# A change to a kernel

A Trainium2 kernel in raw Bass. Each change is traced through the code before it is run; then its result is given, and at the end why.

## The inputs

From the reference program:

~~~python
D_MODEL = 1024
BATCH = 1
SEQ = 256
DEPTH = 2
HEAD_DIM = 64
NSA_HEADS = 8
NSA_GROUPS = 2
NSA_HPG = NSA_HEADS // NSA_GROUPS
CMP_LEN = 32
CMP_STRIDE = 16
CMP_HIDDEN = 256
SEL_BLK = 64
N_SEL = 16
WINDOW = 512
DSA_HEADS = 8
DSA_KV_RANK = 128
IDX_HEADS = 8
IDX_DIM = 64
DSA_TOPK = 256
DIFF_HEADS = 8
DIFF_DIM = 64
D_FF = 4 * D_MODEL
NUM_BUCKETS = 32
MAX_DISTANCE = 128
REL_HEADS = NSA_HEADS + DSA_HEADS
QBLK = 128
N_EVEN = (DEPTH + 1) // 2
N_ODD = DEPTH // 2
ALPHA = (2 * DEPTH) ** 0.25
BETA = (8 * DEPTH) ** -0.25
NEG_INF = -1e30
BIG = 1e9
EPS = 1e-5
NSA_Q = NSA_HEADS * HEAD_DIM
NSA_KV = 2 * NSA_GROUPS * HEAD_DIM
NSA_GATE = NSA_HEADS * 3
DSA_Q = DSA_HEADS * HEAD_DIM
EVEN_SIZES = (NSA_Q, NSA_KV, NSA_KV, NSA_KV, NSA_GATE, DSA_Q, DSA_KV_RANK, IDX_HEADS * IDX_DIM, IDX_DIM, IDX_HEADS)
EVEN_IN = sum(EVEN_SIZES)
EVEN_OUT = NSA_Q + DSA_HEADS * HEAD_DIM
ODD_IN = 3 * DIFF_HEADS * 2 * DIFF_DIM
ODD_OUT = DIFF_HEADS * 2 * DIFF_DIM
DEPTH_2 = 1
CONV_W = 5
def setup_inputs(seed=0):
    out = dict(first_inputs(seed))
    for name, value in second_inputs(seed + 1).items():
        if name != "x":
            out[name + "_2"] = value
    return out
def setup_inputs(seed=0):
    import zlib
    import numpy as np
    out = dict(_drawn_inputs(seed))
    spreads = {}
    factors = {'nsa_pe_k': 19.988,
     'dsa_kv_norm': 8.0,
     'diff_subln': 8.0,
     'dn_out_norm_2': 11.687,
     'q_norm_2': 27.356,
     'k_norm_2': 27.284,
     'norm_mix_post_2': 3.6,
     'norm_mlp_pre_2': 13.642,
     'norm_mlp_post_2': 51.804}
    for name, (base, spread) in spreads.items():
        noise = np.random.default_rng([zlib.crc32(name.encode()), seed]).standard_normal(out[name].shape)
        drawn = base * np.exp(spread * noise) if base else spread * noise
        out[name] = __import__('jax').numpy.asarray(drawn.astype(out[name].dtype))
    for name, factor in factors.items():
        out[name] = (out[name] * factor).astype(out[name].dtype)
    return out
~~~

## The kernel

This version passes the check below. Parts that the changes do not touch are left out, as marked.

~~~python
import math
from contextlib import ExitStack
from functools import partial
import numpy as np
import concourse.bass as bass
from concourse import mybir
F32 = mybir.dt.float32
F32R = mybir.dt.float32r
ALU = mybir.AluOpType
ACT = mybir.ActivationFunctionType
AX_X = mybir.AxisListType.X
ROOTS = "natural_log_exp_and_others"
# ... lines 13 to 18 left out
META = 16
# ... lines 20 to 27 left out
CMP_LEN, CMP_STRIDE = 32, 16
# ... lines 29 to 57 left out
    at = np.where(dist >= 0, t5_bucket(dist), NUM_BUCKETS)
# ... lines 59 to 113 left out
    def at(self, *name):
        return self.told.get(name, (None, 1)) if self.counting else self.told[name]
# ... lines 116 to 127 left out
    def at(self, name, times=1):
        return self.sems.get(name), 16 * times
# ... lines 130 to 158 left out
        self.at, self.top = 0, 0
# ... lines 160 to 213 left out
        at, n = at_n
        w = w[:, at * n:at * n + n, :]
    return np.ascontiguousarray(w).reshape(P, -1)
def program(nc, I, out):
    ctx = ExitStack()
    with ctx:
        mem = Memory(nc)
        pe, act, vec, pool = (Signal(nc, ctx, n) for n in ("tensor", "scalar", "vector", "gpsimd"))
# ... lines 222 to 227 left out
        eps6 = mem.take("eps6", 1)
# ... lines 229 to 320 left out
        after = late_at + (6 + 2 * LEVELS) * P
# ... lines 322 to 329 left out
        OUT2 = IN2 + 11
        MLP2 = OUT2 + 4
# ... lines 332 to 348 left out
        LOADS = [
# ... lines 350 to 357 left out
            *w(IN2, IN2 + 1, IN2 + 2), *raw_("ba"), *w(*range(IN2 + 3, OUT2 + 4)), *w(*range(MLP2, MLP2 + 2 * N_UP))]
# ... lines 359 to 390 left out
        def low_made(c):
            return vec.at("low", c)
        def ring_free(item):
            if item[0] == "w":
                return low_made(item[1])
# ... lines 396 to 403 left out
        def lower_weights(e, c):
            high, low = weights(c)
            e.wait_ge(*act.at("high", c))
            e.tensor_tensor(low, in_ring(("w", c)), high.bitcast(F32), ALU.subtract).then_inc(*vec.up("low", c))
# ... lines 408 to 445 left out
        def rsqrt(e, dst, src, scale, eps, *told):
            n = src.shape[0]
            e.activation(dst, src, ACT.Ln, bias=eps[0:n, 0:1], scale=scale).then_inc(*act.up())
            e.wait_ge(*act.now())
            e.activation(dst, dst, ACT.Exp, scale=-0.5).then_inc(*act.up(*told))
# ... lines 451 to 535 left out
        def project(e, c, dst, n=2):
            e.wait_ge(*low_made(c))
# ... lines 538 to 672 left out
        def ev_scalar(e):
# ... lines 674 to 696 left out
            rsqrt(e, stats[:, 0, 4:6], stats[:, 0, 0:2], 1.0 / P, eps5, "ckv_root")
# ... lines 698 to 774 left out
        def ev_vector(e):
# ... lines 776 to 778 left out
            e.memset(eps6, 1e-6).then_inc(*vec.up("ones"))
# ... lines 780 to 805 left out
            lower_weights(e, 0)
            lower_weights(e, 1)
# ... lines 808 to 825 left out
            lower_weights(e, 2)
# ... lines 827 to 831 left out
            for j in range(8):
# ... lines 833 to 841 left out
                if j == 4:
                    lower_weights(e, 3)
            ada_put(e, 0, 5)
            lower_weights(e, 4)
# ... lines 846 to 848 left out
            lower_weights(e, 5)
# ... lines 850 to 855 left out
            lower_weights(e, 6)
            lower_weights(e, 7)
# ... lines 858 to 892 left out
        def ev_gpsimd(e):
# ... lines 894 to 911 left out
            first = (2 * P - 1 - (P + CMP_LEN - 1)) // CMP_STRIDE + 1
            e.wait_ge(*pool.at("bc_blank"))
            e.wait_ge(*landed.at("bias", 2))
            e.tensor_copy(bc[:, 0:8, 0:first], bias[:, 0:8, P + CMP_LEN - 1::CMP_STRIDE]).then_inc(*pool.up())
# ... lines 916 to 977 left out
        def out_multiply(e, tag, c, src, t, first, last):
            w_ = weights(c)
            for kk, (h_, l_) in enumerate(src):
                for half in range(2):
                    cs = half_cols(half)
                    m = split_mm(e, ps.of((tag, t, half))[:, :], (h_[:, tok(t)], l_[:, tok(t)]),
                                 (w_[0][:, kk, cs], w_[1][:, kk, cs]), first and kk == 0, last and kk == KW - 1)
            return m
        def out_step(e, tag, c, src, first):
            e.wait_ge(*low_made(c))
            for t in range(QT):
                m = out_multiply(e, tag, c, src, t, first, False)
# ... lines 990 to 996 left out
        def out_tail(e, tag, cs, srcs, second=None, whole=True):
            e.wait_ge(*low_made(cs[0]))
            if whole:
                out_multiply(e, tag, cs[0], srcs[0], 0, False, False)
            for t in range(QT):
                for half, name in enumerate(("out_half", "out")):
# ... lines 1003 to 1006 left out
                    if t == 0 and half == 0:
                        e.wait_ge(*low_made(cs[1]))
# ... lines 1009 to 1049 left out
        def attention_tensor(e):
            for d in range(8):
# ... lines 1052 to 1058 left out
                elif d < 3:
                    if d == 1:
                        e.wait_ge(*low_made(7))
# ... lines 1062 to 1184 left out
        def attention_vector(e):
# ... lines 1186 to 1213 left out
            for u in range(len(NSA)):
# ... lines 1215 to 1228 left out
                if u == 11:
                    lower_weights(e, EV_OUT)
# ... lines 1231 to 1248 left out
            lower_weights(e, EV_OUT + 1)
            for step in range(2, 8 + 4):
# ... lines 1251 to 1262 left out
                if step in (3, 8):
                    lower_weights(e, EV_OUT + 2 + step // 8)
# ... lines 1265 to 1268 left out
            lower_weights(e, MLP0)
# ... lines 1270 to 1307 left out
        def feature_high(e, by, tag, t, i, dst, halves_, at, rows=P):
# ... lines 1309 to 1311 left out
        def feature_low(e, tag, t, i, dst, halves_, at, rows=P):
# ... lines 1313 to 1328 left out
        def norm_scalar(e, tag, c0):
            g, b = mod_cols[:, 0, :], mod_cols[:, 1, :]
            for t in range(QT):
                mean, var, tmp, rstd, shift = statistic(t)
                e.wait_ge(*vec.at("var", tag, t))
                rsqrt(e, rstd, var, 1.0, eps5, "root", tag, t)
# ... lines 1335 to 1371 left out
        def norm_vector(e, tag, sub, x_ready, c0):
# ... lines 1373 to 1376 left out
            def normalize(t):
                mean, var, tmp, rstd, shift = statistic(t)
                e.wait_ge(*act.at("root", tag, t))
# ... lines 1380 to 1399 left out
            lower_weights(e, c0 + 1)
# ... lines 1401 to 1417 left out
        def mlp_tensor(e, tag, base, between, behind, beside={}):
            u_of = lambda i: [(uH[:, i % US * KW + k, :], uL[:, i % US * KW + k, :]) for k in range(KW)]
            for step in range(N_UP + LAG):
                if step < N_UP:
                    c = up_at(base, step)
                    b = ps.take(e, ("up", tag, step), act, "relu", tag, step)
                    e.wait_ge(*low_made(c))
# ... lines 1425 to 1467 left out
        def mlp_vector(e, tag, base, tmp, between, beside={}):
            end = len(WEIGHTS)
            lower_weights(e, base + 2)
            for step in range(N_UP + LAG):
                if step < N_UP:
                    grp = u_group(step)
                    lower_weights(e, up_at(base, step) + 3)
# ... lines 1475 to 1477 left out
                if 0 <= step - LAG < N_UP - 2 and down_at(base, step - LAG) + 3 < end:
                    lower_weights(e, down_at(base, step - LAG) + 3)
# ... lines 1480 to 1497 left out
        def pair_product(e, i, part):
            c = OD + 3 * i + part
            b = ps.take(e, ("pair", i, part), act, "pair", i, part)
            e.wait_ge(*low_made(c))
# ... lines 1502 to 1509 left out
        def diff_tensor(e):
# ... lines 1511 to 1521 left out
            for step in range(STEPS):
# ... lines 1523 to 1557 left out
                if step == 9:
                    e.wait_ge(*low_made(OD_OUT + 1))
# ... lines 1560 to 1566 left out
        def diff_scalar(e):
# ... lines 1568 to 1579 left out
            def pair_root(i):
# ... lines 1581 to 1588 left out
                rsqrt(e, o_st[:, i % 2, 1], o_st[:, i % 2, 0], 1.0 / P, eps5, "o_root", i)
# ... lines 1590 to 1626 left out
        def diff_vector(e):
            def fill(k):
                if k in FILLS:
                    i, part = FILLS[k]
                    lower_weights(e, OD + 3 * i + part + 2)
# ... lines 1632 to 1653 left out
            for i in range(2):
                lower_weights(e, OD + 2 + i)
                new_residual(e, "m0", 2, i)
            for step in range(STEPS):
# ... lines 1658 to 1680 left out
                if step == 7:
                    lower_weights(e, OD_OUT + 2)
                if step in (6, 8):
                    pair_low((step - 6) // 2)
            lower_weights(e, OD_OUT + 3)
# ... lines 1686 to 1688 left out
            lower_weights(e, MLP1)
        TT_ROWS = (P, P, META)
        TOK_AT = (META, META + P, 0)
        mem.at = after_cols
# ... lines 1693 to 1703 left out
        kv_tok = mem.take("kv_tok", 3, 2, 512)
# ... lines 1705 to 1709 left out
        mem.at = two_at
# ... lines 1711 to 1714 left out
        early_at = [RING_ENDS[(RING_AT["w", OUT2 + 2] + d) % SLOTS] - SLOT for d in range(2)]
        late_bufs = [RING_ENDS[(RING_AT["w", OUT2 + 4] + d) % SLOTS] - SLOT for d in range(2)]
# ... lines 1717 to 1727 left out
        mem.at = phase_base + 4640
# ... lines 1729 to 1733 left out
        rst = mem.take("rst", 3, 10)
        q_scale = mem.take("q_scale", QT, 8)
        o_acc = mem.take("o_acc", QT, 512)
# ... lines 1737 to 1742 left out
        mem.at = after_cols
# ... lines 1744 to 1753 left out
        def rows_of(t):
            return slice(TOK_AT[t], TOK_AT[t] + TT_ROWS[t])
# ... lines 1756 to 1758 left out
        def meta_norm_scalar(e):
# ... lines 1760 to 1762 left out
            rsqrt(e, rms[0:META, 1, 2:3], rms[0:META, 0, 2:3], 1.0 / D, eps6)
# ... lines 1764 to 1775 left out
        def two_norms_scalar(e):
            for t in range(QT):
                mean, var, tmp, rstd, shift = statistic(t)
                e.wait_ge(*vec.at("var", "m1", t))
                rsqrt(e, rstd, var, 1.0, eps5, "root", "m1", t)
# ... lines 1781 to 1784 left out
                e.activation(stats[:, t, 20:21], sums[:, 0:1], ACT.Identity, bias=eps6, scale=1.0 / D).then_inc(*act.up())
# ... lines 1786 to 1788 left out
                rsqrt(e, rms[:, 1, t:t + 1], sums[:, 1:2], 1.0 / D, stats[:, t, 20:21], "rms", t)
# ... lines 1790 to 1801 left out
        def two_norms_vector(e):
            def first_norm(t):
# ... lines 1804 to 1811 left out
                e.wait_ge(*act.at("root", "m1", t))
# ... lines 1813 to 1834 left out
            lower_weights(e, IN2 + 1)
        def conv_product(e, c, i0):
            e.wait_ge(*low_made(c))
# ... lines 1838 to 1845 left out
        def rows_product(e, c, name):
            e.wait_ge(*low_made(c))
# ... lines 1848 to 1857 left out
        def rows_tensor(e, kv):
            for t in (2, 0, 1):
                r = TT_ROWS[t]
                b = ps.take(e, ("kv_tok", kv, t), act, "kv_tok", kv, t)
# ... lines 1862 to 1864 left out
                m.then_inc(*pe.up("kv_tok", kv, t))
        def rows_scalar(e, kv):
            for t in (2, 0, 1):
                r = TT_ROWS[t]
                e.wait_ge(*pe.at("kv_tok", kv, t))
                e.activation(kv_tok[0:r, t, kv, :], ps.of(("kv_tok", kv, t))[0:r, :], ACT.Copy).then_inc(
                    *act.up("kv_tok", kv, t))
        def in_tensor(e, axial, ahead):
# ... lines 1873 to 1884 left out
            for t in range(3):
                r = TT_ROWS[t]
# ... lines 1887 to 1890 left out
            e.wait_ge(*low_made(IN2 + 6))
# ... lines 1892 to 1908 left out
        def norm_logs(e, g4):
            for i in range(4 * g4, 4 * g4 + 4):
                e.wait_ge(*pe.at("sums", i))
                e.activation(conv[:, i, 0:L2], ps.of(("sums", i))[:, 0:L2], ACT.Ln, bias=eps6[:, 0:1]).then_inc(*act.up("ln", i))
            grp = slice(4 * g4, 4 * g4 + 4)
            e.wait_ge(*act.now())
            e.activation(conv[:, grp, 0:L2], conv[:, grp, 0:L2], ACT.Exp, scale=-0.5).then_inc(*act.up("rsqrt", g4))
        def in_scalar(e, axial, ahead):
# ... lines 1917 to 1934 left out
            for t in range(3):
                r = TT_ROWS[t]
# ... lines 1937 to 1961 left out
            for half in range(2):
# ... lines 1963 to 1965 left out
                if half == 0:
                    rows_scalar(e, 0)
                    steps_of(ahead, 1)
                    round_weights(e, OUT2)
# ... lines 1970 to 1972 left out
        def in_vector(e, axial, ahead):
# ... lines 1974 to 1980 left out
                    e.tensor_scalar(cT[:, i, :], conv[:, i, 0:L2], tap(i, 0), None, ALU.mult).then_inc(*vec.up("tap", i, 0))
                for j in range(1, 5):
                    for i in group:
                        e.wait_ge(*vec.at("tap", i, j - 1))
                        e.scalar_tensor_tensor(cT[:, i, :], conv[:, i, j:j + L2], tap(i, j), cT[:, i, :], ALU.mult, ALU.add).then_inc(
                            *vec.up("tap", i, j))
            lower_weights(e, IN2 + 2)
            lower_weights(e, IN2 + 3)
            taps(1)
            lower_weights(e, IN2 + 4)
            lower_weights(e, IN2 + 5)
            taps(0)
            e.memset(ba[:, 2, :], 0.0).then_inc(*vec.up())
            e.wait_ge(*vec.now())
            e.wait_ge(*pe.at("raw", "ba"))
            for t in range(3):
                r = TT_ROWS[t]
                c = e.tensor_copy(ba[0:r, t, :], ps.of("ba")[0:r, t * 16:t * 16 + 16])
                c.then_inc(*(vec.up("ba") if t == 2 else vec.up()))
            for c in range(IN2 + 6, IN2 + 9):
                lower_weights(e, c)
            taps(2)
            for g4 in (1, 0):
                grp = slice(4 * g4, 4 * g4 + 4)
                e.wait_ge(*act.at("rsqrt", g4))
                if g4 == 0:
                    e.scalar_tensor_tensor(cT[:, grp, :], conv[:, grp, 0:L2], P ** -0.5, cT[:, grp, :], ALU.mult, ALU.mult).then_inc(
                        *vec.up("l2", 0))
                else:
                    e.tensor_tensor(cT[:, grp, :], conv[:, grp, 0:L2], cT[:, grp, :], ALU.mult).then_inc(*vec.up("l2", 1))
            b_, g_, tmp, tmp2 = ba[:, :, 0:8], ba[:, :, 8:16], st2[:, :, 8:16], st2[:, :, 16:24]
            e.wait_ge(*act.at("a_log"))
            e.tensor_scalar(ex_row, ex_row, -1.0, None, ALU.mult).then_inc(*vec.up())
            e.tensor_scalar(tmp, b_, -EXP_MAX, None, ALU.max).then_inc(*vec.up("b_max"))
            e.tensor_tensor(g_, g_, dtb_row.unsqueeze(1).broadcast_to([P, 3, 8]), ALU.add).then_inc(*vec.up())
            e.wait_ge(*vec.now())
            e.tensor_scalar(tmp2, g_, -1.0, None, ALU.mult).then_inc(*vec.up())
            e.wait_ge(*vec.now())
            e.tensor_tensor(tmp2, g_, tmp2, ALU.max).then_inc(*vec.up("g_abs"))
            e.wait_ge(*act.at("b_exp"))
            e.tensor_scalar(tmp, tmp, 1.0, None, ALU.add).then_inc(*vec.up())
            e.wait_ge(*vec.now())
            e.reciprocal(b_, tmp).then_inc(*vec.up())
            e.wait_ge(*act.at("g_ln"))
            e.scalar_tensor_tensor(g_, g_, 0.0, tmp2, ALU.max, ALU.add).then_inc(*vec.up())
            e.wait_ge(*vec.now())
            e.tensor_tensor(g_, g_, ex_row.unsqueeze(1).broadcast_to([P, 3, 8]), ALU.mult).then_inc(*vec.up("bg"))
            lower_weights(e, IN2 + 9)
            steps_of(ahead, 2)
            lower_weights(e, IN2 + 10)
            steps_of(axial, 1)
            steps_of(ahead, 1)
            steps_of(axial, 2)
            steps_of(ahead, 1)
            lower_weights(e, OUT2)
            steps_of(axial, 1)
        def in_gpsimd(e):
            e.wait_ge(*vec.at("x", "m1", QT - 1))
            e.memset(conv[:, :, 0:2], 0.0).then_inc(*pool.up())
            e.memset(conv[:, :, L2 + 2:L2 + 4], 0.0).then_inc(*pool.up("pads"))
            for g4 in (1, 0):
                e.wait_ge(*act.at("silu", g4))
                for i in range(4 * g4, 4 * g4 + 4):
                    e.tensor_tensor(conv[:, i, 0:L2], cT[:, i, :], cT[:, i, :], ALU.mult).then_inc(*pool.up("square", i))
            rotate_gpsimd(e, 0)
            blank_gpsimd(e, 0, 0)
            rotate_gpsimd(e, 1)
# ... lines 2048 to 2056 stand in the diff
            for _ in range(n):
                next(axial)
        def of_chunk(d, t):
            C, back = TT_ROWS[t], (d if t < 2 else 0)
            return C, back, rows_of(t), t < 2, lambda n: buf[d, t][n][0:C, :, 0:C]
        def wide(a):
            return a.unsqueeze(1).broadcast_to([a.shape[0], 4, a.shape[1]])
        def by_head(b, C, n=None):
            return b[0:C, :].rearrange("p (h c) -> p h c", h=4)[:, :, 0:C if n is None else n]
        def per_head(c):
            return c.unsqueeze(2).broadcast_to([c.shape[0], 4, P])
        def by_half(b, rows, n, at=0, groups=4):
            return b[rows, at:at + groups * HALF].rearrange("p (g c) -> p g c", g=groups)[:, :, 0:n]
        def halves_of(k, B, C, real, back):
            if not real:
                return (slice(0, C),), None, None, B["x"][0:C], B["w"][0:C, :, 0:C]
            x = B["x"].rearrange("p a b -> p (a b)").rearrange("p (g c) -> p g c", g=8)
            w = B["w"].rearrange("p a b -> p (a b)")[:, 0:4 * HALF].rearrange("p (g c) -> p g c", g=4)
            return HALVES, HALVES[back], HALVES[1 - back], x, w
        before = {(0, 0): (0, 2), (0, 1): (0, 0), (1, 1): (1, 2), (1, 0): (1, 1)}
        def delta_tensor(e, d, t, first):
            C, back, cols_, real, v_ = of_chunk(d, t)
            k = (d, t)
            B, S = buf[k], state[d]
            n_levels = LEVELS if real else 4
            M1 = masks[0:C, back, 0:C]
            parts, near, far, xs, ws = halves_of(k, B, C, real, back)
            N = HALF if real else C
            at = lambda h: slice(h * HALF, h * HALF + N)
            g = ba[0:C, t, 8 + 4 * d:12 + 4 * d]
            four = lambda b: [b[0:C, h * P:h * P + C] for h in range(4)]
            b = ps.take(e, ("gc", k), act, "e_tot_in", k)
# ... lines 2089 to 2098 stand in the diff
            n = P if real else C
            b = ps.take(e, ("R", k), act, "a", k)
            e.wait_ge(*act.at("w", k))
            for h in range(4):
                m = e.matmul(b[0:n, h * P:h * P + C], B["w"][0:C, h, 0:n], M1, start=True, stop=True)
            m.then_inc(*pe.up("R", k))
            yield
            b = ps.take(e, ("K", k), vec, "a", k)
            e.wait_ge(*vec.at("l2", 0))
            for h, o in enumerate(four(b)):
                m = e.matmul(o, cT[:, 4 + h, cols_], cT[:, 4 + h, cols_], start=True, stop=True)
            m.then_inc(*pe.up("K", k))
            yield
            b = ps.take(e, ("aT", k), act, "aT", k)
            e.wait_ge(*vec.at("a", k))
            for h, o in enumerate(four(b)):
                m = e.transpose(o, B["a"][0:C, h, 0:C], ident[0:C, 0:C])
            m.then_inc(*pe.up("aT", k))
            yield
            if k == (0, 2):
                keep_running(e, 6, "x", k)
            for l in range(1, n_levels):
                b = ps.take(e, ("w", k, l), vec, "w", k, l)
                e.wait_ge(*vec.at("x", k, l - 1))
                for h in range(4):
                    if l == JOIN:
                        m = e.matmul(b[far, at(h)], B["aT"][near, h, far], xs[near, h, :], start=True, stop=True)
                    else:
                        for r in parts:
                            m = e.matmul(b[r, at(h)], B["aT"][r, h, r], xs[r, h, :], start=True, stop=True)
                m.then_inc(*pe.up("w", k, l))
                yield
                e.wait_ge(*vec.at("w", k, l))
                e.wait_ge(*vec.at("xT", k, l - 1))
                b = ps.take(e, ("xT", k, l), vec, "xT", k, l)
                for h in range(4):
                    if l == JOIN:
                        m = e.matmul(b[near, at(h)], ws[far, h, :], B["xT"][far, h, far], start=True, stop=True)
                        continue
                    if l < n_levels - 1:
                        for r in parts:
                            e.matmul(b[r, at(h)], xs[r, 4 + h, :], ws[r, h, :], start=True, stop=True)
                    for r in parts:
                        m = e.matmul(b[r, at(4 + h)], ws[r, h, :], xs[r, 4 + h, :], start=True, stop=True)
                m.then_inc(*pe.up("xT", k, l))
                yield
            if real:
                b = ps.take(e, ("qk", k), vec, "qk", k)
                for h, o in enumerate(four(b)):
                    m = e.matmul(o, cT[:, 4 + h, cols_], cT[:, h, cols_], start=True, stop=True)
                m.then_inc(*pe.up("qk", k))
                b = ps.take(e, ("nw", k), act, "nw", k)
                e.wait_ge(*act.at("rows", k))
                e.wait_ge(*pool.at("blank", k))
                e.wait_ge(*vec.at("xT", k, n_levels - 1))
                for h, o in enumerate(four(b)):
                    m = e.matmul(o, B["bek"][:, h, :], B["xT"][:, h, :], start=True, stop=True)
                m.then_inc(*pe.up("nw", k))
                yield
            b = ps.take(e, ("vn", k), act, "vn", k)
            if real:
                e.wait_ge(*act.at("nw", k))
                e.wait_ge(*vec.at("s", before[k]))
            else:
                e.wait_ge(*vec.at("xT", k, n_levels - 1))
                e.wait_ge(*act.at("rows", k))
            for h in range(4):
                o = b[0:C, tok(h)]
                m = e.matmul(o, B["xT"][:, h, :] if real else xs[:, 4 + h, :], B["bv"][0:C, h, :], start=True, stop=not real)
                if real:
                    m = e.matmul(o, B["x"][:, h, :], S[:, h, :], start=False, stop=True)
            m.then_inc(*pe.up("vn", k))
            yield
            if real:
                b = ps.take(e, ("o", k), vec, "o_acc", k)
                e.wait_ge(*pool.at("qdec", k))
                e.wait_ge(*act.at("vn", k))
                e.wait_ge(*vec.at("qk", k))
                for h in range(4):
                    e.matmul(b[:, tok(h)], B["qdec"][:, h, :], S[:, h, :], start=True, stop=False)
                    m = e.matmul(b[:, tok(h)], B["qk"][:, h, :], B["bek"][:, h, :], start=False, stop=True)
                m.then_inc(*pe.up("o", k))
                if not first:
                    return
            else:
                e.wait_ge(*act.at("vn", k))
            b = ps.take(e, ("s", k), vec, "s", k)
            e.wait_ge(*act.at("kdec", k))
            for h in range(4):
                m = e.matmul(b[:, tok(h)], B["kdec"][0:C, h, :], B["bek"][0:C, h, :], start=True, stop=True)
            m.then_inc(*pe.up("s", k))
            yield
        def delta_scalar(e, d, t, first):
            C, back, cols_, real, v_ = of_chunk(d, t)
            k = (d, t)
            B, S, st = buf[k], state[d], dst_[k]
            n_levels = LEVELS if real else 4
            gc, e_tot, e_gc, e_last, bg = (st[:, i, :] for i in range(5))
            beta, g = ba[0:C, t, 4 * d:4 * d + 4], ba[0:C, t, 8 + 4 * d:12 + 4 * d]
            n = P if real else C
            rows_level = 1 if first else 3
            def scaled_rows(name, kv, scale, *told):
                for h in range(4):
                    e.activation(B[name][0:C, h, :], kv_tok[0:C, t, kv, tok(h)], ACT.Copy, scale=scale[0:C, h:h + 1]).then_inc(
                        *(act.up(*told) if h == 3 else act.up()))
            b = ps.of(("gc", k))
            e.wait_ge(*pe.at("gc", k))
            e.activation(gc[0:C], b[0:C, 0:4], ACT.Copy).then_inc(*act.up())
            e.activation(e_last, b[:, 4:8], ACT.Exp).then_inc(*act.up())
            e.activation(e_tot[0:C], b[0:C, 4:8], ACT.Copy).then_inc(*act.up("e_tot_in", k))
            e.activation(B["w"][0:C, :, 0:n], g.unsqueeze(2).broadcast_to([C, 4, n]), ACT.Copy).then_inc(*act.up("w", k))
            e.wait_ge(*vec.at("e_tot", k))
            e.activation(e_tot[0:C], e_tot[0:C], ACT.Exp).then_inc(*act.up())
            e.activation(e_gc[0:C], gc[0:C], ACT.Exp).then_inc(*act.up("e_gc", k))
            yield
            e.wait_ge(*vec.at("R", k))
            if real:
                e.activation(B["qdec"], ps.of(("R", k))[:, :].rearrange("p (h c) -> p h c", h=4), ACT.Exp).then_inc(*act.up("qdec", k))
            e.activation(v_("a"), v_("a"), ACT.Exp, scale=-1.0).then_inc(*act.up("a", k))
            yield
            if k == (0, 2):
                round_weights(e, OUT2 + 1)
            if k == (0, 0):
                e.activation(B["qk"], B["qk"], ACT.Exp).then_inc(*act.up("qk", k))
            yield
            e.wait_ge(*pe.at("aT", k))
            e.activation(v_("aT"), by_head(ps.of(("aT", k)), C), ACT.Copy).then_inc(*act.up("aT", k))
            if real and k != (0, 0):
                e.activation(B["qk"], B["qk"], ACT.Exp).then_inc(*act.up("qk", k))
            yield
            for l in range(1, n_levels):
                if l == rows_level:
                    if not first:
                        e.wait_ge(*pe.at("s", (d, 2)))
                    e.wait_ge(*vec.at("bg", k))
                    scaled_rows("bv", 1, beta)
                yield
                if l == rows_level:
                    if t == 2:
                        e.wait_ge(*low_made(OUT2 + 1))
                    scaled_rows("bek", 0, bg, "rows", k)
                if l == rows_level + 1 and first:
                    scaled_rows("kdec", 0, e_tot, "kdec", k)
                yield
            if real:
                e.wait_ge(*pe.at("nw", k))
                e.activation(B["x"], by_head(ps.of(("nw", k)), P), ACT.Copy, scale=-1.0).then_inc(*act.up("nw", k))
                yield
            e.wait_ge(*pe.at("vn", k))
            e.activation(B["bek"][0:C], by_head(ps.of(("vn", k)), C, P), ACT.Copy).then_inc(*act.up("vn", k))
            yield
            if real and not first:
                return
            yield
        def delta_vector(e, d, t, first):
            C, back, cols_, real, v_ = of_chunk(d, t)
            k = (d, t)
            B, S, st = buf[k], state[d], dst_[k]
            n_levels = LEVELS if real else 4
            gc, e_tot, e_gc, e_last, bg = (st[:, i, :] for i in range(5))
            beta = ba[0:C, t, 4 * d:4 * d + 4]
            parts, near, far, xs, ws = halves_of(k, B, C, real, back)
            N = HALF if real else C
            level = lambda l, back_, r: wide(half_masks[r, JOIN * back_ + l, 0:N])
            e.wait_ge(*act.at("e_tot_in", k))
            e.tensor_tensor(e_tot[0:C], e_tot[0:C], gc[0:C], ALU.subtract).then_inc(*vec.up("e_tot", k))
            e.wait_ge(*act.at("e_gc", k))
            e.tensor_tensor(bg[0:C], e_gc[0:C], beta, ALU.mult).then_inc(*vec.up("bg", k))
            yield
            Rv = ps.of(("R", k))[:, :].rearrange("p (h c) -> p h c", h=4)
            e.wait_ge(*pe.at("R", k))
            for h in range(4):
                e.scalar_tensor_tensor(B["a"][0:C, h, 0:C], Rv[0:C, h, 0:C], gc[0:C, h:h + 1], masks[0:C, 2 + back, 0:C],
                                       ALU.subtract, ALU.max).then_inc(*vec.up())
                if real:
                    e.scalar_tensor_tensor(B["qk"][0:C, h, 0:C], Rv[0:C, h, 0:C], gc[0:C, h:h + 1], masks[0:C, 4 + back, 0:C],
                                           ALU.subtract, ALU.min).then_inc(*vec.up())
            vec.also("R", k)
            yield
            K = ps.of(("K", k))
            e.wait_ge(*act.at("a", k))
            e.wait_ge(*pe.at("K", k))
            for h in range(4):
                e.scalar_tensor_tensor(B["a"][0:C, h, 0:C], K[0:C, h * P:h * P + C], beta[:, h:h + 1], B["a"][0:C, h, 0:C],
                                       ALU.mult, ALU.mult).then_inc(*vec.up())
            vec.also("a", k)
            yield
# ... lines 2286 to 2293 stand in the diff
            vec.also("x0", k)
            e.wait_ge(*vec.at("x0", k))
# ... lines 2296 to 2301 stand in the diff
                e.wait_ge(*pe.at("w", k, l))
                if l == JOIN:
                    e.tensor_copy(ws[far], by_half(b, far, N)).then_inc(*vec.up("w", k, l))
                else:
                    e.tensor_tensor(ws, by_half(b, slice(0, C), N), level(l, 1 - back, slice(0, C)), ALU.mult).then_inc(*vec.up("w", k, l))
                yield
                b = ps.of(("xT", k, l))
                e.wait_ge(*pe.at("xT", k, l))
                if l == JOIN:
                    e.tensor_scalar(B["xT"][near, :, far], by_half(b, near, N), -1.0, None, ALU.mult).then_inc(*vec.up("xT", k, l))
                elif l == JOIN - 1:
                    e.tensor_tensor(xs[near, 0:4, :], xs[near, 0:4, :], by_half(b, near, N), ALU.subtract).then_inc(*vec.up("x", k, l))
                    for r in parts:
                        e.tensor_tensor(B["xT"][r, :, r], xs[r, 4:8, :], by_half(b, r, N, 4 * HALF), ALU.subtract).then_inc(*vec.up())
                    vec.also("xT", k, l)
                elif l == n_levels - 1:
                    e.tensor_tensor(xs[:, 4:8, :], xs[:, 4:8, :], by_half(b, slice(0, C), N, 4 * HALF), ALU.subtract).then_inc(
                        *vec.up("xT", k, l))
                else:
                    e.tensor_tensor(xs, xs, by_half(b, slice(0, C), N, 0, 8), ALU.subtract).then_inc(*vec.up("x", k, l))
                    vec.also("xT", k, l)
                yield
            if real:
                e.wait_ge(*act.at("qk", k))
                e.wait_ge(*pe.at("qk", k))
                e.tensor_tensor(B["qk"], B["qk"], by_head(ps.of(("qk", k)), P), ALU.mult).then_inc(*vec.up("qk", k))
                yield
            yield
            if real:
                e.wait_ge(*pe.at("o", k))
                b = ps.of(("o", k))[:, :]
# ... lines 2333 to 2338 stand in the diff
            e.wait_ge(*pe.at("s", k))
            if real:
                for h in range(4):
                    e.scalar_tensor_tensor(S[:, h, :], S[:, h, :], e_last[:, h:h + 1], b[:, tok(h)], ALU.mult,
                                           ALU.add).then_inc(*vec.up())
                vec.also("s", k)
# ... lines 2345 to 2351 stand in the diff
                for k, start in [c for c in waiting if c[1] == n]:
                    live.append(ahead if k == (0, 0) else chunks(*k, k[1] == 2 or k[0] == k[1]))
                waiting = [c for c in waiting if c[1] > n]
                steps, done, left = (2 if n < 6 or n % 2 else 1), 0, []
                for i, c in enumerate(live):
                    if next(c, "end") != "end":
                        left.append(c)
                    while done * len(live) < steps * (i + 1):
                        next(axial, None)
                        done += 1
                live = left
                n += 1
            for _ in axial:
                pass
        AXIAL = [(pair, t) for pair in range(4) for t in range(QT)]
        def axial_tensor(e):
            for t in range(3):
                r = TT_ROWS[t]
                yield
                yield
                yield
                yield
                if t < 2:
                    b = ps.take(e, ("aT", t), act, "aT", t)
                    e.wait_ge(*pool.at("rot", t))
                    for i in range(4):
                        m = e.transpose(b[:, tok(i)], rot[:, 2 * i:2 * i + 2, :].rearrange("p a b -> p (a b)"), ident)
                    m.then_inc(*pe.up("aT", t))
                b = ps.take(e, ("akT", t), act, "akT", t)
                e.wait_ge(*pool.at("rot", t))
                e.transpose(b[:, 0:r], rot[0:r, 8:10, :].rearrange("p a b -> p (a b)"), ident[0:r, 0:r]).then_inc(*pe.up("akT", t))
                yield
            for step in range(len(AXIAL) + 2):
                u = step - 2
                if u >= 0:
                    pair, t = AXIAL[u]
                    g = pair // 2
                    if t == 0:
                        ps.take(e, ("heads2", pair), vec, "o", "axial", 4 + pair, hold=True)
                    o = ps.of(("heads2", pair))
                    e.wait_ge(*act.at("paT", u))
                    for kt in range(3):
                        r = TT_ROWS[kt]
                        for i, lo in enumerate(HALVES):
                            m = e.matmul(o[lo, tok(t)], av[0:r, kt, HALVES[g]], paT[u % 2][0:r, i, tok(kt)], start=kt == 0, stop=kt == 2)
                    m.then_inc(*pe.up("avalues", u))
                    if t == 1:
                        pe.also("heads2", pair)
                        ps.give(("heads2", pair))
                    yield
                u = step - 1
                if 0 <= u < len(AXIAL):
                    for i in range(2):
                        z = za[u % 2][:, i, :]
                        b = ps.take(e, ("aturn", u, i), act, "paT", u)
                        e.wait_ge(*act.at("ap", u, i))
                        e.transpose(b[:, 0:P], z[:, 0:P], ident)
                        e.transpose(b[:, P:2 * P], z[:, P:2 * P], ident)
                        e.transpose(b[0:META, 2 * P:3 * P], z[:, SEQ:L2], ident).then_inc(*pe.up("aturn", u, i))
                    yield
                u = step
                if u < len(AXIAL):
                    pair, t = AXIAL[u]
                    for i in range(2):
                        ps.take(e, ("alogits", u, i), act, "ae", u, i)
                    if u == 0:
                        e.wait_ge(*act.at("akT", 2))
                    for i, lo in enumerate(HALVES):
                        e.matmul(ps.of(("alogits", u, i))[:, 0:L2], aT[lo, pair, tok(t)], akT[lo, pair // 2, :],
                                 start=True, stop=True).then_inc(*pe.up("alogits", u, i))
                    yield
        def axial_scalar(e):
            def square(t):
# ... lines 2425 to 2443 stand in the diff
                e.wait_ge(*pe.at("akT", t))
                for g in range(2):
                    for half in range(2):
                        c = e.activation(akT[HALVES[half], g, t * P:t * P + r], ps.of(("akT", t))[HALVES[g], 0:r], ACT.Copy)
                        c.then_inc(*(act.up("akT", t) if g and half else act.up()))
                yield
            for step in range(len(AXIAL) + 2):
                u = step - 2
                if u >= 0:
                    if u % 2:
                        head_out_scalar(e, 4 + u // 2, ("heads2", u // 2), "axial")
                    yield
                u = step - 1
                if 0 <= u < len(AXIAL):
                    if u >= 2:
                        e.wait_ge(*pe.at("avalues", u - 2))
                    for i in range(2):
                        b, p_ = ps.of(("aturn", u, i)), paT[u % 2][:, i, :]
                        e.wait_ge(*pe.at("aturn", u, i))
                        e.activation(p_[:, 0:SEQ], b[:, 0:SEQ], ACT.Copy).then_inc(*act.up())
                        e.activation(p_[0:META, SEQ:UC], b[0:META, SEQ:UC], ACT.Copy).then_inc(
                            *(act.up("paT", u) if i else act.up()))
                    yield
                u = step
                if u < len(AXIAL):
                    pair, t = AXIAL[u]
                    z, st = za[u % 2], ast[u % 2]
                    if u >= 2:
                        e.wait_ge(*pe.at("aturn", u - 2, 1))
                    e.wait_ge(*vec.at("amax", u))
                    for i in range(2):
                        h = 2 * pair + i
                        e.activation(z[:, i, :], ps.of(("alogits", u, i))[:, 0:L2], ACT.Exp, bias=st[:, i, 0:1],
                                     scale=q_scale[:, t, h:h + 1], accum_out=st[:, i, 1:2]).then_inc(*act.up("ae", u, i))
                    for i in range(2):
                        e.wait_ge(*vec.at("arecip", u, i))
                        e.activation(z[:, i, :], z[:, i, :], ACT.Copy, scale=st[:, i, 2:3]).then_inc(*act.up("ap", u, i))
                    yield
        def rotate_vector(e, t):
            r, h0 = TT_ROWS[t], 0 if t < 2 else 8
            e.wait_ge(*act.at("rot_square", t))
            e.tensor_reduce(rst[0:r, 0, h0:10], sqk[0:r, h0:10, :], AX_X, ALU.add).then_inc(*vec.up("rot_sum", t))
        def blank_gpsimd(e, d, t):
            back = d
            e.wait_ge(*pool.now())
            e.wait_ge(*act.at("w", (d, t)))
            e.memset(buf[d, t]["xT"][HALVES[1 - back], :, HALVES[back]], 0.0).then_inc(*pool.up("blank", (d, t)))
        def decay_gpsimd(e, d, t):
            B = buf[d, t]
            e.wait_ge(*pool.now())
            e.wait_ge(*act.at("qdec", (d, t)))
            e.tensor_tensor(B["qdec"], B["qdec"], cT[:, 0:4, rows_of(t)], ALU.mult).then_inc(*pool.up("qdec", (d, t)))
        def rotate_gpsimd(e, t):
            r, h0 = TT_ROWS[t], 0 if t < 2 else 8
            x_, sq_ = aqk[0:r, t, h0:10, :], sqk[0:r, h0:10, :]
            n = 10 - h0
            k_ = x_[:, n - 2:n, :]
            e.wait_ge(*pool.now())
            e.wait_ge(*act.at("rot_square", t))
            if t < 2:
                e.tensor_tensor(x_[:, 0:8, :], x_[:, 0:8, :], qk_norm_row[0:r, 0:1, :].broadcast_to([r, 8, 64]), ALU.mult).then_inc(
                    *pool.up())
            e.tensor_tensor(k_, k_, qk_norm_row[0:r, 1:2, :].broadcast_to([r, 2, 64]), ALU.mult).then_inc(*pool.up("rot_k", t))
            e.wait_ge(*act.at("rot_root", t))
            e.wait_ge(*pool.at("rot_k", t))
            e.tensor_tensor(k_, k_, rst[0:r, 1, 8:10].unsqueeze(2).broadcast_to([r, 2, 64]), ALU.mult).then_inc(*pool.up("rot_in", t))
            if t < 2:
                e.tensor_scalar(q_scale[:, t, :], rst[:, 1, 0:8], SCALE, None, ALU.mult).then_inc(*pool.up("q_scale", t))
            turned = lambda v: v.rearrange("p n (a s d) -> p n a s d", a=2, s=2)
            lo_, hi_ = (turned(x_)[:, :, :, i, :] for i in range(2))
            o_lo, o_hi = (turned(rot[0:r, h0:10, :])[:, :, :, i, :] for i in range(2))
# ... lines 2515 to 2517 left out
            e.wait_ge(*vec.at("rot_sum", t))
# ... lines 2519 to 2566 left out
        def end_tensor(e):
            out_begin(e, "y2")
            for n, i in enumerate((2, 3)):
                e.wait_ge(*vec.at("o", "axial", 2 * i + 1))
                out_step(e, "y2", OUT2 + n, heads_of(i), n == 0)
            for t in range(QT):
                b = ps.take(e, ("dn", t), vec, "dn", t)
                e.wait_ge(*vec.at("dn_gated", t))
                for h in range(4):
                    m = e.transpose(b[:, tok(h)], o_acc[:, t, tok(h)], ident)
# ... lines 2577 to 2579 left out
            out_tail(e, "y2", (OUT2 + 2, OUT2 + 3), (heads_of(0), heads_of(1)))
# ... lines 2581 to 2595 left out
        def post_norm_scalar(e, tag, t, beside=()):
# ... lines 2597 to 2605 left out
            e.activation(st[:, 3:4], st[:, 2:3], ACT.Ln, bias=eps6[:, 0:1], scale=scale).then_inc(*act.up())
# ... lines 2607 to 2611 left out
        def mlp_length_scalar(e):
            for t in range(QT):
# ... lines 2614 to 2617 left out
                e.activation(st[:, 9:10], st[:, 8:9], ACT.Ln, bias=eps6[:, 0:1], scale=1.0 / D).then_inc(*act.up())
# ... lines 2619 to 2623 left out
        def end_scalar(e):
            mlp_pre = col("mlp_pre", 0, KT)
            for t in range(QT):
                e.wait_ge(*vec.at("dn_sum", t))
                rsqrt(e, st2[:, t, 4:8], st2[:, t, 0:4], 1.0 / P, eps6, "dn_root", t)
            round_weights(e, OUT2 + 2)
# ... lines 2630 to 2633 left out
            round_weights(e, OUT2 + 3)
# ... lines 2635 to 2663 left out
        def end_vector(e):
            for t in range(QT):
                o4 = o_acc[:, t, :].rearrange("p (h c) -> p h c", h=4)
# ... lines 2667 to 2674 left out
                e.tensor_tensor(o_acc[:, t, :], o_acc[:, t, :], z_tok[:, t, :], ALU.mult).then_inc(*vec.up("dn_gated", t))
            lower_weights(e, OUT2 + 2)
# ... lines 2677 to 2680 left out
            lower_weights(e, OUT2 + 3)
            lower_weights(e, MLP2)
# ... lines 2683 to 2689 left out
            lower_weights(e, MLP2 + 1)
# ... lines 2691 to 2799 left out
        def late_loads(e):
# ... lines 2801 to 2807 left out
            for t in range(3):
                r = TT_ROWS[t]
# ... lines 2810 to 2817 left out
        BESIDE = {2: early_loads, 4: second_loads, LOAD_AT["ada", 0, 5, 0]: lambda e: gate_load(e, 0, 0), LOAD_AT["ada", 0, 6, 1]: compression_loads, LOAD_AT["ada", 0, 8, 0]: mixer_loads,
# ... lines 2819 to 2822 left out
                  LOAD_AT["w", MLP1 + 8]: late_loads, LOAD_AT["w", OUT2 + 2]: post_mix_load,
                  LOAD_AT["w", MLP2 + 4]: post_mlp_load}
        DELTA_ENDS = {("w", OUT2 + 2): lambda: pe.at("xT", (0, 1), LEVELS - 1), ("w", OUT2 + 3): lambda: pe.at("xT", (1, 0), LEVELS - 1),
# ... lines 2826 to 2895 left out
~~~

## The check

Each version is built for the chip and then run in the instruction-level simulator with its race detector on. The run must end, and the outputs must be finite and agree with the reference within bounds. A version can fail by a data race, a semaphore race, a deadlock, NaN or inf, wrong values, a read of memory that it has not written, or a refusal by the build. The simulator fills memory that was never written with NaN and refuses most reads of bytes that still belong to an earlier tile.

## Change 1, to the kernel above

~~~diff
--- before.py
+++ after.py
@@ -2048,9 +2048,9 @@
             blank_gpsimd(e, 1, 1)
             rotate_gpsimd(e, 2)
             for d in range(2):
+                blank_gpsimd(e, d, 1 - d)
+            for d in range(2):
                 decay_gpsimd(e, d, d)
-            for d in range(2):
-                blank_gpsimd(e, d, 1 - d)
             for d in range(2):
                 decay_gpsimd(e, d, 1 - d)
         def steps_of(axial, n):
@@ -2089,10 +2089,9 @@
             e.wait_ge(*vec.at("bg"))
             if t == 2:
                 e.wait_ge(*landed.at("late", LATE))
-                e.wait_ge(*act.at("kv_tok", 1, 1))
                 e.wait_ge(*low_made(IN2 + 10))
             elif not first:
-                e.wait_ge(*low_made(OUT2 + 1))
+                e.wait_ge(*low_made(OUT2 + d))
             e.matmul(b[0:C, 0:4], M1, g, start=True, stop=True)
             e.matmul(b[:, 4:8], ones[0:C, :], g, start=True, stop=True).then_inc(*pe.up("gc", k))
             yield
@@ -2286,8 +2285,6 @@
             e.wait_ge(*vec.at("a", k))
             for r in parts:
                 e.tensor_tensor(xs[r, 0:4, :], B["a"][r, :, r], level(0, 1 - back, r), ALU.mult).then_inc(*vec.up())
-            if k == (0, 2):
-                lower_weights(e, OUT2 + 1)
             e.wait_ge(*act.at("aT", k))
             for r in parts:
                 e.tensor_tensor(xs[r, 4:8, :], B["aT"][r, :, r], level(0, back, r), ALU.mult).then_inc(*vec.up())
@@ -2296,6 +2293,8 @@
             e.tensor_tensor(xs, half_masks[0:C, 2 * JOIN, 0:N].unsqueeze(1).broadcast_to([C, 8, N]), xs, ALU.subtract).then_inc(
                 *vec.up("x", k, 0))
             vec.also("xT", k, 0)
+            if k == (1, 1):
+                lower_weights(e, OUT2 + 1)
             yield
             for l in range(1, n_levels):
                 b = ps.of(("w", k, l))
@@ -2333,6 +2332,7 @@
                 if first:
                     e.tensor_copy(o_acc[:, t, :], b).then_inc(*vec.up("o_acc", k))
                 else:
+                    e.wait_ge(*vec.at("o_acc", (t, t)))
                     e.tensor_tensor(o_acc[:, t, :], o_acc[:, t, :], b, ALU.add).then_inc(*vec.up("o_acc", k))
                     return
             b = ps.of(("s", k))
@@ -2345,7 +2345,7 @@
             else:
                 e.tensor_copy(S, by_head(b, P)).then_inc(*vec.up("s", k))
             yield
-        CHUNKS = (((0, 2), 0), ((1, 2), 0), ((0, 0), 0), ((1, 1), 0), ((0, 1), 4), ((1, 0), 4))
+        CHUNKS = (((0, 2), 0), ((1, 2), 0), ((0, 0), 0), ((1, 1), 0), ((0, 1), 1), ((1, 0), 5))
         def beside_axial(chunks, axial, ahead):
             live, waiting, n = [], list(CHUNKS), 0
             while live or waiting:
@@ -2425,19 +2425,24 @@
                 r, h0 = TT_ROWS[t], 0 if t < 2 else 8
                 e.wait_ge(*(pool.at("rot", t - 1) if t else act.at("aq1")))
                 e.activation(sqk[0:r, h0:10, :], aqk[0:r, t, h0:10, :], ACT.Square).then_inc(*act.up("rot_square", t))
+            def root(t):
+                r, h0 = TT_ROWS[t], 0 if t < 2 else 8
+                e.wait_ge(*vec.at("rot_sum", t))
+                rsqrt(e, rst[0:r, 1, h0:10], rst[0:r, 0, h0:10], 1.0 / 64, eps6, "rot_root", t)
             for t in range(3):
-                r, h0 = TT_ROWS[t], 0 if t < 2 else 8
+                r = TT_ROWS[t]
                 if t == 0:
                     square(t)
                 yield
-                e.wait_ge(*vec.at("rot_sum", t))
-                rsqrt(e, rst[0:r, 1, h0:10], rst[0:r, 0, h0:10], 1.0 / 64, eps6, "rot_root", t)
+                if t == 0:
+                    root(t)
                 yield
                 yield
                 if t < 2:
                     square(t + 1)
                 yield
                 if t < 2:
+                    root(t + 1)
                     e.wait_ge(*pe.at("aT", t))
                     e.activation(aT[:, :, tok(t)], ps.of(("aT", t))[:, :].rearrange("p (a b) -> p a b", a=4), ACT.Copy).then_inc(
                         *act.up("aT", t))
~~~

### Trace

1. Hunks in order.
- `in_gpsimd`: `blank_gpsimd` for (0,1) and (1,0) now precedes the decays of (0,0) and (1,1). It touches `xT` and `qdec`.
- `delta_tensor`: the `kv_tok` wait goes for t == 2; non-first chunks wait for `low_made(OUT2 + d)`, not OUT2 + 1.
- `delta_vector`: `lower_weights(e, OUT2 + 1)` moves from chunk (0,2), mid-x0, to chunk (1,1), after x0.
- `delta_vector`: a wait on `o_acc`, (t, t) comes before the add.
- `CHUNKS`: (0,1) starts at 1 instead of 4, and (1,0) at 5 instead of 4.
- `axial_scalar`: `rsqrt` for t = 1, 2 moves into `root(t + 1)`, after the next `square`.

2. Pool order. `decay_gpsimd(0,0)` now stands behind `blank_gpsimd(1,0)`, which waits for `act.at("w", (1, 0))`. That ACT instruction is issued at trip n = 5 and needs PE's gc of (1,0), also at n = 5. Who needs the decay? PE at `e.wait_ge(*pool.at("qdec", k))` for (0,0), the step after vn. With 4 opening steps and two per level, this lies well beyond n = 5, even with `ahead` advanced four steps. For (1,1), started at n = 0, it is later still. The new Pool order closes no cycle.

3. The removed wait on `kv_tok`, 1, 1. `scaled_rows` reads `kv_tok` on ACT, which wrote it, and it has no wait of its own on those bytes. Is the read still ordered? In (0,2), ACT waits for `vec.at("e_tot", k)` in its first step. The Vector engine issues that after `act.at("e_tot_in", k)`, an ACT increment later than the `kv_tok` increments. ACT is a strict FIFO, and the count can be met only once the earlier increments have been made. At n = 0, (0,2) comes before (0,0) in `live`, so (0,0)'s `bv` read follows it too. The RAW is covered for both, provided `rows_scalar(e, 1)` sits in `in_scalar`; that call is left out.

4. `low_made(OUT2 + d)`. For (0,1) this is OUT2, lowered near the end of `in_vector`. For (1,0) it is OUT2 + 1, lowered in chunk (1,1). The placement of `buf` and the value of `SLOTS` are left out, so whether (0,1)'s buffers sit only in space freed by OUT2 cannot be settled from the printed lines.

5. The moved lowering. On ACT, (0,2)'s `bek` waits for `low_made(OUT2 + 1)`. Counting its yields: step 0 gc, 1 `a`, 2 `round_weights(e, OUT2 + 1)`, 3 `aT`, 4 `bv`, 5 `bek`. The wait is met at n = 5. The Vector engine lowers in (1,1) at step 3 (0 e_tot, 1 R, 2 `a`, 3 x0), so n = 3. Its input `act.at("high", OUT2 + 1)` is issued at ACT n = 2, and `aT` of (1,1) at ACT n = 3. All of these precede ACT n = 5. PE's gc of (1,0) at n = 5 is served as well.

6. The new `o_acc` wait. For (0,1), t = 1, it names (1,1); for (1,0) it names (0,0). The Vector step of o is the same in each real chunk, so (1,1) started at 0 comes one trip before (0,1) started at 1. (0,0) comes long before (1,0). The waited increment stands earlier in the Vector queue, so the wait adds ordering and cannot block.

7. `CHUNKS`. With start 1, step s of (0,1) runs at n = 1 + s on every engine. `delta_scalar` for (0,1) has `first` False, since k[1] is not 2 and 0 is not 1, so `rows_level = 3`. Its steps are:
- 0: gc to e_gc
- 1: `qdec` and `a`
- 2: the empty or `round_weights` part
- 3: `aT`
- 4, 5: l = 1
- 6, 7: l = 2
- 8: l = 3, first half.

Step 8 contains `if not first: e.wait_ge(*pe.at("s", (d, 2)))`, before `scaled_rows("bv", 1, beta)`. It is issued at n = 9.

8. When can PE give s of (0,2)? That chunk has `n_levels` 4. In `delta_tensor`, steps 0 to 3 are gc, R, K and aT, the levels l = 1, 2, 3 take steps 4 to 9, vn is step 10 and s is step 11, at n = 11. Before s stands, in the `else` arm for a chunk that is not real, `e.wait_ge(*act.at("vn", k))`.

In `delta_scalar` for (0,2), steps 0 to 3 are the opening and l = 1, 2, 3 take steps 4 to 9. Step 10 is `e.wait_ge(*pe.at("vn", k))` followed by the `bek` activation that does `act.up("vn", k)`. Started at 0, it is issued at n = 10.

9. Joining these: ACT at n = 9 waits for PE's s of (0,2). PE's s waits for ACT's vn of (0,2), which stands in the ACT queue at n = 10, behind the blocked wait. ACT is a strict FIFO and its stream cannot step past a wait. Does order inside a trip help? No, because n = 9 and n = 10 are different trips. Could another PE increment meet the count? `pe.at` names the count reached by s itself, and matmuls complete in program order, so PE cannot reach it while stopped before s.

Could (0,2) be further along? It enters `live` at n = 0 and each `next(c)` moves it one yield; only (0,0) is taken from `ahead`. With the old start of 4 the wait stood at n = 12, after vn at n = 10, which is why this cycle did not exist before.

10. (1,0) with start 5 meets its own wait for s of (1,2) at n = 13, after ACT's n = 10, so no cycle arises there. It does not undo the one in step 9.

11. Axial `root`. `square(t + 1)` sits at the fourth step of trip t. `root(t + 1)` follows one yield later and waits for `rot_sum`, t + 1. `rotate_vector` supplies that from `rot_square`, t + 1, but its placement among the Vector steps is left out. `rst` is written on the same rows and columns as before. Within `root`, `rsqrt` waits for its own Ln through `act.now()`. On ACT, the wait for `pe.at("aT", t)` now follows the root; PE's aT t needs `rot`, t, which comes from the earlier root. No cycle is visible in the printed lines.

12. Weighing. Steps 2, 3, 5 and 6 close on printed lines. Steps 4 and 11 rest partly on omitted ones. Step 9 is a closed circle from printed yield counts alone, and it holds on every schedule: ACT n = 9 → PE s(0,2) → ACT n = 10. A possible race over `buf` would be only possible, not certain. The forecast is that the run stops with ACT and PE waiting on each other.

Verdict before the run: it deadlocks (chance of passing: 4 in 100).

### Result

The version deadlocked.

~~~text
DeadlockException: Deadlock detected!
simulate(): machine quiescent with 16 timeline(s) still parked — deadlock:
  Core 0: PE waits for ACT, ACT waits for PE.
  Core 0: PE is stuck at I-6338 (EventSemaphore
~~~

## Trying a fix

Step 9 found this circle; the message's "PE waits for ACT, ACT waits for PE" is it, and its text is cut at I-6338. The repair must place (0,1)'s `bv` wait after (0,2)'s `vn`; `rows_level` does so while keeping start 1.

~~~diff
--- before.py
+++ after.py
@@ -2196,5 +2196,5 @@
             beta, g = ba[0:C, t, 4 * d:4 * d + 4], ba[0:C, t, 8 + 4 * d:12 + 4 * d]
             n = P if real else C
-            rows_level = 1 if first else 3
+            rows_level = 1 if first else 4
             def scaled_rows(name, kv, scale, *told):
                 for h in range(4):
~~~

The wait of (0,1) moves to step 10, n = 11, behind ACT's `vn` of (0,2) at n = 10; PE gives s at n = 11. For (1,0) it moves to n = 15. Likely seven levels leave room before `nw` needs `rows`. The wait itself stays, so reuse remains guarded. Starting (0,1) at 1 may still expose a race over left-out `buf` placement, or a later cycle that this one hid. Chance of passing: 71 in 100.

The patched version passed the check.

The run confirms that the circle is gone with (0,1) still starting at 1; the patched version was not run on a chip. The patch cures the fault. It also moves the rows of (1,0) from n = 13 to n = 15, though that wait was already safe. The forecast's seven levels are a guess at left-out lines, and the reuse that the wait guards depends on the placement of `buf`, also left out. The run tested no other hunk alone.

## Why change 1 failed

The rule is that a wait must not stand in its engine's queue ahead of work that the awaited producer itself needs. It follows from the code's order together with the Trainium skill's PSUM page, which gives ScalarE a strict FIFO. Before the change, the start of 4 put this wait at n = 12, behind `vn` of (0,2) in ACT's queue. A chip would hang too (not run).

The trace in hindsight. Steps 7 to 9 decided it, and their counts hold. Step 12 is wrong to say that steps 2, 3 and 5 close on printed lines. Step 2 needs the value of `LEVELS`, step 3 itself rests on the place of `rows_scalar(e, 1)`, and step 5 needs the body of `round_weights`; all three are left out.

Step 9 takes PE to be stopped before s of (0,2), at the wait for `vn`. The message does not confirm which PE wait it is. PE may have parked earlier, at another wait on ACT work queued behind the blocked wait, and the cycle holds either way.

Steps 4 and 11 also rested partly on left-out lines. The patched version keeps the removal of the `kv_tok` wait, `low_made(OUT2 + d)`, the moved lowering, the Pool order and `root(t + 1)`, so the check finds no fault in them together. Their safety on a chip is not run.

To carry over. When a change moves a cross-engine wait, or moves work that the awaited producer needs, recount the place of both in the engine's queue. In an interleaved schedule, compare their trips, and their order inside a trip where the trips are equal.
